# A change to a kernel

A Trainium2 kernel in Tile. Each change is traced through the code before it is run; then its result is given, and at the end why.

## The inputs

From the reference program:

~~~python
D_MODEL = 1024
BATCH = 1
SEQ = 1024
DEPTH = 2
GRID_W = 64
EPS = 1e-6
ROPE_THETA = 10000.0
Q_BLOCK = 128
MLA_HEADS = 6
MLA_NOPE = 64
MLA_ROPE = 32
MLA_V = 64
MLA_QK = MLA_NOPE + MLA_ROPE
Q_LORA = 256
KV_LORA = 128
MLA_WIDTH = MLA_HEADS * MLA_V
NA_HEADS = 6
NA_DIM = 64
NA_WIDTH = NA_HEADS * NA_DIM
NA_KR_MAX = 8
NA_KC = 16
DIFF_HEADS = 4
DIFF_QK = 32
DIFF_V = 2 * DIFF_QK
DIFF_WIDTH = DIFF_HEADS * DIFF_V
MIX_WIDTH = MLA_WIDTH + NA_WIDTH + DIFF_WIDTH
IN_SIZES = (Q_LORA, KV_LORA, MLA_ROPE, 3 * NA_WIDTH, 3 * DIFF_WIDTH, MLA_WIDTH, NA_WIDTH, DIFF_WIDTH)
N_IN = sum(IN_SIZES)
IN_SPLITS = tuple(sum(IN_SIZES[:i + 1]) for i in range(len(IN_SIZES) - 1))
kernel_name = "hybrid_mla_natten_diff_encoder"
_drawn_inputs = setup_inputs
def setup_inputs(seed: int = 0) -> dict:
    key = jax.random.key(seed)
    ks = jax.random.split(key, 24)
    f32 = jnp.float32
    L = DEPTH
    def nrm(k, shape, s):
        return jax.random.normal(k, shape, f32) * s
    def gain(k, shape):
        return 1.0 + 0.05 * jax.random.normal(k, shape, f32)
    return {
        "x": jax.random.normal(ks[0], (BATCH, SEQ, D_MODEL), f32),
        "c": jax.random.normal(ks[1], (BATCH, D_MODEL), f32),
        "ada_w": nrm(ks[2], (L, D_MODEL, 3 * D_MODEL), 0.5 * D_MODEL ** -0.5),
        "ada_b": nrm(ks[3], (L, 3 * D_MODEL), 0.02),
        "norm_g": gain(ks[4], (L, D_MODEL)),
        "w_in": nrm(ks[5], (L, D_MODEL, N_IN), D_MODEL ** -0.5),
        "q_lat_g": gain(ks[6], (L, Q_LORA)),
        "w_uq": nrm(ks[7], (L, Q_LORA, MLA_HEADS * MLA_QK), Q_LORA ** -0.5),
        "kv_lat_g": gain(ks[8], (L, KV_LORA)),
        "w_ukv": nrm(ks[9], (L, KV_LORA, MLA_HEADS * (MLA_NOPE + MLA_V)), KV_LORA ** -0.5),
        "mla_q_g": gain(ks[10], (L, MLA_QK)),
        "mla_k_g": gain(ks[11], (L, MLA_QK)),
        "na_q_g": gain(ks[12], (L, NA_DIM)),
        "na_k_g": gain(ks[13], (L, NA_DIM)),
        "na_rpb": nrm(ks[14], (L, NA_HEADS, 2 * NA_KR_MAX - 1, 2 * NA_KC - 1), 0.1),
        "diff_q_g": gain(ks[15], (L, DIFF_QK)),
        "diff_k_g": gain(ks[16], (L, DIFF_QK)),
        "lam_q1": nrm(ks[17], (L, DIFF_QK), 0.1),
        "lam_k1": nrm(ks[18], (L, DIFF_QK), 0.1),
        "lam_q2": nrm(ks[19], (L, DIFF_QK), 0.1),
        "lam_k2": nrm(ks[20], (L, DIFF_QK), 0.1),
        "subln_g": gain(ks[21], (L, DIFF_V)),
        "w_out": nrm(ks[22], (L, MIX_WIDTH, D_MODEL), MIX_WIDTH ** -0.5),
    }
def setup_inputs(seed=0):
    import zlib
    import numpy as np
    out = dict(_drawn_inputs(seed))
    spreads = {}
    factors = {'ada_b': 4.734,
     'norm_g': 7.898,
     'q_lat_g': 8.0,
     'w_uq': 4.107,
     'kv_lat_g': 8.0,
     'mla_q_g': 8.0,
     'mla_k_g': 8.0,
     'na_q_g': 8.0,
     'na_k_g': 8.0,
     'na_rpb': 8.0,
     'diff_q_g': 8.0,
     'diff_k_g': 8.0,
     'lam_q1': 8.0,
     'lam_k1': 8.0,
     'lam_q2': 8.0,
     'lam_k2': 8.0,
     'subln_g': 8.0}
    for name, (base, spread) in spreads.items():
        noise = np.random.default_rng([zlib.crc32(name.encode()), seed]).standard_normal(out[name].shape)
        drawn = base * np.exp(spread * noise) if base else spread * noise
        out[name] = __import__('jax').numpy.asarray(drawn.astype(out[name].dtype))
    for name, factor in factors.items():
        out[name] = (out[name] * factor).astype(out[name].dtype)
    return out
~~~

## The kernel

This version passes the check below. Parts that the changes do not touch are left out, as marked.

~~~python
import math
from contextlib import ExitStack
from functools import partial
import numpy as np
import concourse.bass as bass
import concourse.tile as tile
from concourse import mybir
from concourse.masks import make_identity
from concourse._compat import with_exitstack
F32 = mybir.dt.float32
F32R = mybir.dt.float32r
AF = mybir.ActivationFunctionType
ALU = mybir.AluOpType
AX = mybir.AxisListType
S = 1024
D = 1024
NT = 8
EPS = 1e-6
NEG = -1.0e30
N_IN = 3360
C_LAT, C_NA, C_DIFF, C_GATE = 0, 416, 1568, 2336
MLA_H, NA_H, DIFF_H = 6, 6, 4
OPT = dict(
    T=2,
    hl=(1, 3, 5, 7, 9, 11, 13, 15),
    na=dict(lead=4, tlead=6, ahead=3, delay=0.0, step=0.0),
    late=((0, 8, 0, 12, 4), (0, 0, 0, 8, 0)),
    next=dict(banks="FOFOFOFO", lo=(0, 1, 2, 3)),
    norms=(((0, 2), "V"), ((2, 2), "G")), ropes=((0, 2), (2, 2)), nas=(4, 5), vafter=2,
    gate=dict(plan=(6,) * 8 + (3, 2, 3, 3) * 34, turn=(2, 3, 4, 6), stage=(1, 2, 3, 4), defer=1, ev="A"),
    mla=dict(order="nkqKQ", lat="V", p=3, lead=6, setup=0.0, ahead=2, delay=0.0, step=0.0, fstep=0.0, vlag=0.0),
    wo=dict(lead=13.0, step=1.4, dve=()),
)
NA_CHUNKS = [(0, 2), (0, 3), (1, 3), (2, 3), (3, 3), (4, 3), (5, 3), (6, 2)]
@with_exitstack
def hybrid_encoder_kernel(
    ctx: ExitStack,
    tc: tile.TileContext,
    x: bass.AP,
    c: bass.AP,
    ada_w: bass.AP,
    ada_b: bass.AP,
    norm_g: bass.AP,
    w_in: bass.AP,
    q_lat_g: bass.AP,
    w_uq: bass.AP,
    kv_lat_g: bass.AP,
    w_ukv: bass.AP,
# ... lines 49 to 65 left out
    depth: int = 2,
    taps: dict | None = None,
):
    nc = tc.nc
    V, A, G, PE = nc.vector, nc.scalar, nc.gpsimd, nc.tensor
    taps = taps or {}
    A.preload_act_table_set("natural_log_exp_and_others")
    cp = ctx.enter_context(tc.tile_pool(name="cp", bufs=1))
    bp = ctx.enter_context(tc.tile_pool(name="bp", bufs=1))
    ps_s = ctx.enter_context(tc.tile_pool(name="ps_s", bufs=2, space=bass.MemoryType.PSUM))
    ps_1 = ctx.enter_context(tc.tile_pool(name="ps_1", bufs=2, space=bass.MemoryType.PSUM))
    dp = ctx.enter_context(tc.tile_pool(name="dp", bufs=1, space=bass.MemoryType.DRAM))
    xmid = dp.tile([S, D], F32, name="xmid")
    nk_d = dp.tile([128, 8, 384], F32, name="nk_d")
    v_d = dp.tile([8, 128, 6, 128], F32, name="v_d")
    wq_d = dp.tile([128, 3072], F32, name="wq_d")
    rpb_pk = dp.tile([depth * NA_H * 15 + 3, 31], F32, name="rpb_pk")
    rpb_rep = dp.tile([depth * NA_H, 129 * 512], F32, name="rpb_rep")
    count = [0]
    def T(pool, tag, shape, dt=F32, bufs=1):
        count[0] += 1
        return pool.tile(shape, dt, tag=tag, name=f"{tag}_{count[0]}", bufs=bufs)
    class Ring:
        def __init__(self, views):
            self.views, self.i = views, 0
        def __call__(self):
            self.i += 1
            return self.views[(self.i - 1) % len(self.views)]
    def pbig(dt=F32):
        return T(bp, "Pb", [128, 4096], dt)
    def cut(t, *spans):
        return Ring([t[:, a:b] for a, b in spans])
    def rawtile(shape, dt=F32):
        return T(bp, "raw", shape, dt, bufs=2)
    def psS():
        return T(ps_s, "S", [128, 1024], F32, bufs=2)
    def psT():
        return T(ps_1, "T", [128, 512], F32, bufs=OPT["T"])
    def psF():
        return T(ps_1, "F", [128, 512], F32, bufs=1) if OPT["T"] < 3 else psT()
    def psO():
        return T(ps_1, "O", [128, 512], F32, bufs=1)
    def f(ap):
        return ap.bitcast(F32)
    def tap(name, ap):
        if name in taps:
            nc.sync.dma_start(taps[name], ap)
    def copy_act(o, i, scale=1.0):
        A.activation(o, i, AF.Copy, scale=scale)
    ident = T(cp, "ident", [128, 128])
# ... lines 116 to 122 left out
    one = T(cp, "one", [128, 1])
# ... lines 124 to 126 left out
    def token_tiles(ap):
        return ap.rearrange("(r g c) d -> g r c d", g=8, c=8)
# ... lines 129 to 135 left out
    A.activation(ssb, csb, AF.Exp, scale=-1.0)
# ... lines 137 to 139 left out
    hT, hparts = [None, None], [None, None]
    def new_hT():
        for th in range(2):
            if th == 0:
                hparts[0] = [(0, T(bp, "R0", [128, 8, 2, 512], F32R), 8)]
            else:
                hparts[1] = [(4 * i, T(bp, f"R1{i}", [128, 4, 2, 512], F32R), 4) for i in range(2)]
            hT[th] = [t[:, k] for _, t, n in hparts[th] for k in range(n)]
    n1 = [T(bp, t, [128, 3, 1024]) for t in ("n1q", "n1k", "n1v")]
    x0 = [t[:, i] for t in n1 for i in range(3)]
    aux = x0.pop(2)
    stage = [T(bp, "nl", [128, 3328]), T(bp, "nd", [128, 6144])]
    wraw = [rawtile([128, 1024]) for _ in range(2)] + [T(cp, "t4", [128, 1024]), stage[0][:, 2048:3328]]
    wraw = [t[:, 0:832].rearrange("p (k n) -> p k n", k=2) for t in wraw]
    stage = [stage[0][:, i * 1024:(i + 1) * 1024] for i in range(2)] + [stage[1][:, i * 1024:(i + 1) * 1024] for i in range(6)]
# ... lines 155 to 160 left out
    vT = [T(cp, f"vT{l}", [128, 48]) for l in range(depth)]
    mod = [T(cp, f"mod{l}", [128, 24]) for l in range(depth)]
    AT = [T(cp, f"AT{l}", [128, 8]) for l in range(depth)]
    def vec_a(l):
        vr = T(cp, "t2", [128, 640])[0:32, 0:128]
        nc.sync.dma_start(vr[0:24], ada_b[l].rearrange("(a b) -> a b", b=128))
        nc.sync.dma_start(vr[24:32], norm_g[l].rearrange("(a b) -> a b", b=128))
        pv = psT()
        PE.transpose(pv[:, 0:32], vr, ident[0:32, 0:32])
        V.tensor_copy(vT[l][:, 0:32], pv[:, 0:32])
    def vec_b(l):
        vr = T(cp, "t2", [128, 640])[0:8, 0:128]
# ... lines 173 to 179 left out
        for r0, src in ((5, na_q_g), (6, na_k_g), (7, subln_g)):
            for e in range(2):
                nc.sync.dma_start(vr[r0:r0 + 1, e * 64:(e + 1) * 64], src[l:l + 1])
        pv = psO()
        PE.transpose(pv[:, 0:8], vr, ident[0:8, 0:8])
        t = vT[l]
        V.tensor_copy(t[:, 32:40], pv[:, 0:8])
        V.tensor_mul(t[:, 40:41], t[:, 37:38], t[:, 38:39])
# ... lines 188 to 193 left out
    def ada_src(l, j0, nb):
        return ada_w[l].rearrange("(p k) n -> p k n", k=8)[:, :, j0 * 128:(j0 + nb) * 128]
    def ada_scale(l, j=slice(0, 8)):
        V.scalar_tensor_tensor(AT[l][:, j], mod[l][:, 8:16][:, j], 1.0, vT[l][:, 24:32][:, j], ALU.add, ALU.mult)
    def ada_load(i):
        raws = [araw() for _ in range(2)]
        for b in range(2):
            nc.sync.dma_start(raws[b], ada_src(0, 2 * i + 8 * b, 2))
        return raws
    def ada_first(i, raws):
        pm = psO()
        for b in range(2):
            for k in range(2):
                for g in range(4):
                    PE.matmul(pm[g * 32:g * 32 + 32, b * 256:(b + 1) * 256], ssp[:, g * 2 + k], raws[b][:, g * 2 + k],
                              start=(k == 0), stop=(k == 1), skip_group_check=True)
        copy_act(arow, pm)
        pm = psO()
        for j in range(4):
            PE.matmul(pm[:, j:j + 1], arow[:, j * 128:(j + 1) * 128], one, start=True, stop=True)
        for b in range(2):
            js = slice(2 * i + 8 * b, 2 * i + 8 * b + 2)
            V.tensor_tensor(mod[0][:, js], pm[:, 2 * b:2 * b + 2], vT[0][:, js], ALU.add)
        ada_scale(0, slice(2 * i, 2 * i + 2))
    def ada_late(l, j, raw):
        src = ada_src(l, j, 1)
        acc = T(cp, "acc", [128, 128], bufs=2)
        for k in range(8):
            if k % 4 == 0:
                nc.sync.dma_start(raw[:, k:k + 4], src[:, k:k + 4])
            if k == 0:
                V.tensor_scalar(acc, raw[:, 0], ssb[:, 0:1], None, ALU.mult)
            else:
                V.scalar_tensor_tensor(acc, raw[:, k], ssb[:, k:k + 1], acc, ALU.mult, ALU.add)
        pm = psO()
        PE.matmul(pm[:, 0:1], acc, one, start=True, stop=True)
        V.tensor_tensor(mod[l][:, j:j + 1], pm[:, 0:1], vT[l][:, j:j + 1], ALU.add)
    def rstd_newton(dst, ss, n, width):
        w = T(cp, "t2", [128, 640])
        v, y, t = w[:, 0:width], w[:, 128:128 + width], w[:, 256:256 + width]
        V.tensor_scalar(v, ss, 1.0 / n, EPS, ALU.mult, ALU.add)
        A.activation(y, v, AF.Ln)
        A.activation(y, y, AF.Exp, scale=-0.5)
        V.tensor_tensor(t, y, y, ALU.mult)
        V.tensor_tensor(t, t, v, ALU.mult)
        V.tensor_scalar(t, t, -0.5, 1.5, ALU.mult, ALU.add)
        V.tensor_tensor(dst, y, t, ALU.mult)
    def rms_scale(st):
        V.tensor_scalar(st[:, 1:2], st[:, 0:1], 1.0 / D, EPS, ALU.mult, ALU.add)
        A.activation(st[:, 2:3], st[:, 1:2], AF.Ln)
        A.activation(st[:, 2:3], st[:, 2:3], AF.Exp, scale=-0.5)
        V.scalar_tensor_tensor(st[:, 3:4], st[:, 2:3], st[:, 1:2], st[:, 2:3], ALU.mult, ALU.mult)
        V.tensor_scalar(st[:, 3:4], st[:, 3:4], -0.5, 1.5, ALU.mult, ALU.add)
        V.tensor_tensor(st[:, 4:5], st[:, 2:3], st[:, 3:4], ALU.mult)
    def norm_tile(l, tt, xt, xr, hbuf):
        h = hbuf.rearrange("p (k n) -> p k n", k=8)
        st = T(cp, "st", [128, 8], bufs=2)
        A.activation(h, xt.rearrange("p (k n) -> p k n", k=8), AF.Square, accum_out=st[:, 0:1])
        rms_scale(st)
        V.tensor_scalar(xr, xt, st[:, 4:5], None, ALU.mult)
        for k0 in (0, 4):
            ps = psT().rearrange("p (k n) -> p k n", k=4)
            for k in range(4):
                PE.transpose(ps[:, k], xr[:, (k0 + k) * 128:(k0 + k + 1) * 128], ident)
            for k in range(4):
                j = k0 + k
                A.activation(h[:, j], ps[:, k], AF.Identity, bias=mod[l][:, j:j + 1], scale=AT[l][:, j:j + 1])
        th, tq = tt // 4, tt % 4
        for k0, t, n in hparts[th]:
# ... lines 263 to 265 left out
            V.tensor_tensor(lo, h[:, k0:k0 + n], f(hi), ALU.subtract)
    def load_block(l, kp, c0, n, piece, raw=None, o=512, loaded=False, act=False, lo=()):
        raw = rawtile([128, 2, 512]) if raw is None else raw
        pieces = []
        if not loaded:
            nc.sync.dma_start(raw[:, :, 0:n], w_rows(l, kp, c0, n))
        for kk in range(2):
            p = piece()
            if act:
                copy_act(p[:, 0:n], raw[:, kk, 0:n])
            else:
                V.tensor_copy(p[:, 0:n], raw[:, kk, 0:n])
            (V if 2 * kp + kk in lo else G).tensor_tensor(p[:, o:o + n], raw[:, kk, 0:n], f(p[:, 0:n]), ALU.subtract)
            pieces.append((p[:, 0:n], p[:, o:o + n]))
        return pieces
    def load_chunk(l, c0, n, piece, raws=(None,) * 4, loaded=(), **kw):
        pieces = []
        for kp in range(4):
            pieces += load_block(l, kp, c0, n, piece, raws[kp], loaded=kp in loaded, **kw)
        return pieces
    def w_rows(l, kp, c0, n):
        return w_in[l, kp * 256:(kp + 1) * 256, c0:c0 + n].rearrange("(k p) n -> p k n", p=128)
    vec_a(0)
    w_sg = T(bp, "sg", [128, 8, 1024], F32R)
    w_ring = Ring([w_sg[:, i] for i in range(8)])
    w_first = [[None] * 8]
    def start_rms(tt):
        st = T(cp, "st", [128, 8], bufs=2)
        A.activation(psS(), x0[tt], AF.Square, accum_out=st[:, 0:1])
        rms_scale(st)
        V.tensor_scalar(x0[tt], x0[tt], st[:, 4:5], 0.0, ALU.mult, ALU.add)
    def start_turn(th, k):
        ps = psF() if k % 3 == 2 else psT()
        for t in range(4):
            PE.transpose(ps[:, t * 128:(t + 1) * 128], x0[th * 4 + t][:, k * 128:(k + 1) * 128], ident)
        copy_act(stage[k].rearrange("p (g r c) -> p g r c", g=8, c=8)[:, :, th * 8:th * 8 + 8],
                 ps.rearrange("p (r g c) -> p g r c", g=8, c=8))
    def start_mod(th, k):
        h = stage[k][:, th * 512:(th + 1) * 512]
        A.activation(hT[th][k][:, 0], h, AF.Identity, bias=mod[0][:, k:k + 1], scale=AT[0][:, k:k + 1])
        A.activation(h, h, AF.Identity, bias=mod[0][:, k:k + 1], scale=AT[0][:, k:k + 1])
        (G if (th * 8 + k) in OPT['hl'] else V).tensor_tensor(hT[th][k][:, 1], h, f(hT[th][k][:, 0]), ALU.subtract)
    def start_project(k, tts):
        w = w_first[0]
        for tt in tts:
            hi, lo = (hT[tt // 4][k][:, i, tt % 4 * 128:(tt % 4 + 1) * 128] for i in range(2))
            PE.matmul(banks[tt], hi, w[k][0], start=(k == 0), stop=False)
            PE.matmul(banks[tt], hi, w[k][1], start=False, stop=False)
            PE.matmul(banks[tt], lo, w[k][0], start=False, stop=(k == 7))
    for tt in range(8):
        nc.sync.dma_start(x0[tt], x_n[tt])
        start_rms(tt)
        if tt % 4 == 3:
            for k in range(8):
                start_turn(tt // 4, k)
    for i in range(4):
        raws = ada_load(i)
        w_first[0][2 * i:2 * i + 2] = load_block(0, i, C_LAT, 416, w_ring, wraw[i], act=True)
        ada_first(i, raws)
        if i == 0:
            new_hT()
            banks = [psS(), psS()]
            banks = [s[:, a:a + 416] for s in banks for a in (0, 512)] + [b()[:, 0:416] for b in (psT, psT, psF)]
        for k in (2 * i, 2 * i + 1):
            for th in (1, 0):
                start_mod(th, k)
            start_project(k, (4, 5, 6, 0, 1, 2, 3))
    vec_b(0)
    banks.append(psO()[:, 0:416])
    for k in range(8):
        start_project(k, (7,))
    ropet = T(cp, "rope", [128, 8, 32])
    for t in range(8):
        src = rope[:, t].rearrange("(r g c) n -> r c g n", r=2, c=8)
        for r in range(2):
            nc.scalar.dma_start(ropet[t * 16 + r * 8:t * 16 + r * 8 + 8], src[r])
    cmask = T(cp, "cmask", [128, 24])
    rmask = T(cp, "rmask", [128, 16])
    def na_masks():
        rm = T(cp, "t2", [128, 640])[:, 0:32]
        cm = lambda o, *ap: bass.AP(tensor=colmask.tensor, offset=colmask.offset + o, ap=[list(i) for i in ap])
        nc.sync.dma_start(cmask, cm(8 * 64, (0, 16), (64, 8), (1, 24)))
        for half in range(2):
            nc.sync.dma_start(rm[half * 64:(half + 1) * 64], cm(half * (48 * 64 + 32), (128, 8), (0, 8), (1, 32)))
        G.tensor_copy(rmask, rm.rearrange("p (j two) -> p j two", two=2)[:, :, 0])
    def rpb_pack():
        for i in range(depth):
            nc.scalar.dma_start(rpb_pk[i * NA_H * 15:(i + 1) * NA_H * 15], na_rpb[i, :, :, 48:79].rearrange("h a b -> (h a) b"))
        nc.scalar.dma_start(rpb_pk[depth * NA_H * 15:], na_rpb[0, 0, 0:3, 48:79])
    def rpb_copies(i):
        base, pk = rpb_rep[i], rpb_pk[i * 15:i * 15 + 1]
        for c, n, run in ((0, 7, 513), (7, 1, 536)):
            dst = bass.AP(tensor=base.tensor, offset=base.offset + 513 * c, ap=[[8 * 512 + 31, 16], [513, n], [1, run]])
            src = bass.AP(tensor=pk.tensor, offset=pk.offset, ap=[[0, 16], [0, n], [1, run]])
            nc.scalar.dma_start(dst, src)
    late = [(0, j) for j in range(16, 24)] + [(1, j) for j in range(24) if depth > 1]
    late_raw, evicted = [None], [None]
    def late_step(n=1):
        for _ in range(n):
            if late:
                if late_raw[0] is None:
                    late_raw[0] = Ring([T(cp, "t4", [128, 8, 128])])
                if evicted[0] is None:
                    ada_late(*late.pop(0), late_raw[0]())
                else:
                    with tc.issue_after(evicted[0].ins):
                        ada_late(*late.pop(0), late_raw[0]())
    for l in range(depth):
        lam_init = 0.8 - 0.6 * math.exp(-0.3 * l)
# ... lines 375 to 379 left out
        piece = Ring([Wsg[:, i] for i in range(8)] + [Wpb[:, i] for i in range(4)])
        piece.i = 8 * len(w_first)
        gpiece = Ring([Wpb[:, i] for i in range(4)])
        def proj_chunk(c0, n, evict, side=None, piece=piece, o=512, steps=8, banks=()):
            pieces = w_first.pop() if w_first else load_chunk(l, c0, n, piece, o=o)
            for tt in range(8):
                th, tq = tt // 4, tt % 4
# ... lines 387 to 397 left out
        def sumsq(ps, n, dsts, there=False):
            sq = ps if there else T(cp, "t2", [128, 640])
            ins = A.activation(sq[:, 0:n], ps, AF.Square)
            for lo_, hi_, w, dst in dsts:
                V.tensor_reduce(dst, sq[:, lo_:hi_].rearrange("p (g w) -> p g w", w=w), AX.X, ALU.add)
            return ins
# ... lines 404 to 406 left out
        def ev_lat(tt, ps):
            evicted[0] = V.tensor_copy(nlat[:, tt], ps)
            sq = T(cp, "t2", [128, 640])
            for i, (a, b) in enumerate(((0, 256), (256, 384), (384, 416))):
                A.activation(sq[:, a:b], ps[:, a:b], AF.Square, accum_out=st_lat[:, i, tt:tt + 1])
        st_d = T(cp, "st_d", [128, 8, 16])
        def ev_dqk(tt, ps):
            evicted[0] = V.tensor_copy(nd[:, tt, 0:512], ps)
            ins = sumsq(ps, 512, [(0, 512, 32, st_d[:, tt])])
            if tt >= 2:
                with tc.issue_after(ins.ins):
                    rpb_copies(l * NA_H + tt - 2)
            elif tt == 0 and l == 0:
                with tc.issue_after(ins.ins):
                    rpb_pack()
# ... lines 422 to 431 left out
        for i, (a, b) in ((1, (256, 384)), (0, (0, 128)), (0, (128, 256))):
            src = nlat[:, :, a:b]
            G.tensor_tensor(src, src, rs_lat[:, i].unsqueeze(2).to_broadcast([128, 8, b - a]), ALU.mult)
        def rope_table(dst, gain, scale):
            cosb, sinb = ropet[:, :, 0:16], ropet[:, :, 16:32]
            for i, (tb, col, s) in enumerate(((cosb, 0, scale), (cosb, 16, scale), (sinb, 0, scale), (sinb, 16, -scale))):
                gcol = gain[:, col:col + 16].unsqueeze(1).to_broadcast([128, 8, 16])
                V.scalar_tensor_tensor(dst[:, :, i * 16:(i + 1) * 16], tb, s, gcol, ALU.mult, ALU.mult)
        def rope_apply(eng, dst, src, tb, tmp, shape):
            m = shape
            cb = tb[:, :, 0:32].unsqueeze(2).to_broadcast([128, 8, m, 32])
            sb = tb[:, :, 32:64].unsqueeze(2).to_broadcast([128, 8, m, 32])
            t1, t2 = tmp
            eng.tensor_tensor(t1, src, cb, ALU.mult)
            eng.tensor_tensor(t2, src, sb, ALU.mult)
            eng.tensor_tensor(dst[..., 0:16], t1[..., 0:16], t2[..., 16:32], ALU.add)
            eng.tensor_tensor(dst[..., 16:32], t1[..., 16:32], t2[..., 0:16], ALU.add)
# ... lines 449 to 462 left out
        def latent_t(kc):
            pt = psS()
            for t in range(8):
                PE.transpose(pt[:, t * 128:(t + 1) * 128], nlat[:, t, kc * 128:(kc + 1) * 128], ident)
            return pt
# ... lines 468 to 484 left out
        def k_norm():
            V.tensor_tensor(st_k, st_k, st_lat[:, 2].unsqueeze(2).to_broadcast([128, 8, 6]), ALU.add)
            rstd_newton(rs_k.rearrange("p a b -> p (a b)"), st_k.rearrange("p a b -> p (a b)"), 96, 48)
            nc.sync.dma_start(nk_d, nk_t)
# ... lines 489 to 507 left out
        def ev_dv(tt, ps):
            copy_act(nd[:, tt, 512:768], ps)
# ... lines 510 to 514 left out
        def rope_src(side, h0, n):
            return nd[:, :, side * 256 + h0 * 64:side * 256 + (h0 + n) * 64].rearrange("p t (m d) -> p t m d", d=32)
# ... lines 517 to 533 left out
        def chain(fn):
            if chained[0] is None:
                ins = fn()
            else:
                with tc.issue_after(chained[0]):
                    ins = fn()
            chained[0] = ins.ins
        obox = {}
        events = []
        def at(key, *fns):
            for fn in fns:
                events.append((key, len(events), fn))
        def run_events():
            for _, _, fn in sorted(events, key=lambda e: e[:2]):
                fn()
            events.clear()
        def transpose_plain(src_cols, dst, n, act):
            pt = psT()
            for i in range(n):
                ins = PE.transpose(pt[:, i * 128:(i + 1) * 128], src_cols(i), ident)
            pv = pt[:, 0:n * 128].rearrange("p (k n) -> p k n", n=128)
            if act:
                copy_act(dst, pv)
            else:
                V.tensor_copy(dst, pv)
            return ins
        def transpose_split(src_cols, hi4, lo4, n):
            pt = psT()
            for i in range(n):
                PE.transpose(pt[:, i * 128:(i + 1) * 128], src_cols(i), ident)
            pv = pt[:, 0:n * 128].rearrange("p (k n) -> p k n", n=128)
            copy_act(hi4, pv)
            V.tensor_tensor(lo4, pv, f(hi4), ALU.subtract)
# ... lines 567 to 586 left out
        def diff_form(h, i):
# ... lines 588 to 590 left out
            box = {}
            def stage():
                box["st"] = env["st"]()
                st = box["st"].rearrange("p (t a b d) -> p t a b d", t=8, a=2, b=2)
                s1 = src[:, :, m].unsqueeze(2).to_broadcast([128, 8, 2, 32])
                hi = st[:, :, 0] if side == 0 else st[:, :, :, 0]
                lo = st[:, :, 1] if side == 0 else st[:, :, :, 1]
                V.tensor_copy(hi, s1)
                G.tensor_tensor(lo, s1, f(hi), ALU.subtract)
            def turn(th):
                if th == 0:
                    env["f"][h, side, m] = env["fr"]()
                ps = psT()
                def pe():
                    for t in range(4):
                        c = (th * 4 + t) * 128
                        ins = PE.transpose(ps.bitcast(F32R)[:, t * 128:(t + 1) * 128], box["st"][:, c:c + 128], identr)
                    return ins
                chain(pe)
                copy_act(env["f"][h, side, m][:, th * 512:(th + 1) * 512], ps)
                env["turned"] += th
            return stage, turn
        class DiffItem:
            def __init__(self, i):
                self.h, self.qt = i // 8, i % 8
                self.o = slice(64 * (i % 2), 64 * (i % 2) + 64)
                self.stt = T(cp, "sm", [128, 8], bufs=8)
            def scores(self, m):
                h, stt = self.h, self.stt
                q, k = env["f"][h, 0, m], env["f"][h, 1, m]
                ps = psS()
                def pe():
                    for a in range(2):
                        ins = PE.matmul(ps[:, a * 512:(a + 1) * 512], q[:, self.qt * 128:(self.qt + 1) * 128],
                                        k[:, a * 512:(a + 1) * 512], start=True, stop=True)
                    return ins
                chain(pe)
                V.tensor_reduce(stt[:, m:m + 1], ps, AX.X, ALU.max, negate=True)
                p = env["p1"][h] if m else env["p0"][h]()
                A.activation(p, ps.rearrange("p (k n) -> p k n", k=8), AF.Exp, bias=stt[:, m:m + 1],
                             accum_out=stt[:, 2 + m:3 + m])
                V.reciprocal(stt[:, 4 + m:5 + m], stt[:, 2 + m:3 + m])
                if m == 0:
                    G.tensor_scalar(p, p, stt[:, 4:5], 0.0, ALU.mult, ALU.add)
                    self.p = p
                else:
                    V.tensor_tensor(stt[:, 5:6], stt[:, 5:6], env["nlam"], ALU.mult)
                    V.scalar_tensor_tensor(self.p, p, stt[:, 5:6], self.p, ALU.mult, ALU.add)
            def turn(self):
                self.pt = env["pt"]()
                for kh in range(2):
                    ps = psT()
                    def pe():
                        for i in range(4):
                            ins = PE.transpose(ps[:, i * 128:(i + 1) * 128], self.p[:, kh * 4 + i], ident)
                        return ins
                    chain(pe)
                    copy_act(self.pt[:, kh * 4:kh * 4 + 4], ps.rearrange("p (k n) -> p k n", n=128))
        def diff_values(pair):
            v = nd[:, :, 512 + pair[0].h * 64:576 + pair[0].h * 64]
            qs = slice(pair[0].qt // 2 * 128, (pair[0].qt // 2 + 1) * 128)
            def pe():
                for k in range(8):
                    for it in pair:
                        ins = PE.matmul(env["O"][it.o, qs], v[:, k], it.pt[:, k], start=(k == 0), stop=(k == 7),
                                        skip_group_check=True)
                return ins
            chain(pe)
        def diff_norm(h):
            A.activation(env["tmp"][0], env["O"], AF.Square)
        def diff_norm2(h):
            y, O, e = env["tmp"][0], env["O"], h % 2
            own, other = slice(64 * e, 64 * e + 64), slice(64 - 64 * e, 128 - 64 * e)
            pss = psT()
            chain(lambda: PE.matmul(pss, blk, y, start=True, stop=True))
            A.activation(y, pss, AF.Ln, bias=epst, scale=1.0 / 64)
            A.activation(y, y, AF.Exp, scale=-0.5)
            V.tensor_tensor(y[own], O[own], y[own], ALU.mult)
            z = T(cp, "t2", [128, 640])[:, 0:512]
            V.tensor_tensor(z[own], O[other], y[other], ALU.mult)
            g = sg[own, 6 + h // 2].rearrange("p (t two n) -> p two t n", two=2, n=128)
            for half, w in ((e, y), (1 - e, z)):
                G.tensor_tensor(g[:, half], g[:, half], w[own].rearrange("p (t n) -> p t n", n=128), ALU.mult)
        sg = T(bp, "sg", [128, 8, 1024])
        gw = {}
        def gate_weights(j):
            raw = env["raw"].rearrange("p (k n) -> p k n", k=8)
            c0 = C_GATE + j * 128
            nc.sync.dma_start(raw, w_in[l, :, c0:c0 + 128].rearrange("(k p) n -> p k n", p=128))
            gw[j] = []
            for half in range(2):
                w = gpiece().rearrange("p (l k n) -> p l k n", l=2, k=4)
                V.tensor_copy(w[:, 0], raw[:, half * 4:half * 4 + 4])
                G.tensor_tensor(w[:, 1], raw[:, half * 4:half * 4 + 4], f(w[:, 0]), ALU.subtract)
                gw[j].append(w)
        def gate_unit(j, th):
# ... lines 687 to 706 left out
            else:
                G.tensor_tensor(g, g, w, ALU.mult)
            yield True
        def gate_stream(order):
            gate_weights(order[0])
            for i, j in enumerate(order):
                if i + 1 < len(order):
                    gate_weights(order[i + 1])
                else:
                    while env["turned"] < 4 * DIFF_H:
                        yield True
                    nq_weights()
                for th in range(2):
# ... lines 720 to 722 left out
        def gates(n):
            due[0] += n
            if due[1]:
                due[1] -= 1
                return
            while due[0] > 0:
                due[0] -= 1
                end = next(stream, stream)
                if end is stream or end:
                    due[1] = OPT["gate"]["defer"] - 1
                    return
        st_n = T(cp, "st_d", [128, 8, 16])[:, 0:6].rearrange("p a b -> p (a b)").rearrange("p (a b) -> p a b", b=12)
        rs_n = T(cp, "rs_d", [128, 8, 16])[:, 0:6].rearrange("p a b -> p (a b)").rearrange("p (a b) -> p a b", b=12)
        n1 = {}
        def nq_weights():
            n1["q"] = T(bp, "n1q", [128, 8, 384])
            raws = n1["q"].rearrange("p t n -> p (t n)").rearrange("p (i k n) -> p i k n", k=2, n=256)
            places = [t[:, i * 512:(i + 1) * 512] for t in env["st"].views for i in range(2)]
            places += [Wp[:, i * 512:(i + 1) * 512] for i in range(4)]
            n1["w"] = load_chunk(l, C_NA, 256, Ring(places), [raws[:, i] for i in range(4)], o=256)
        def nq_unit(tt):
            th, ts_ = tt // 4, slice(tt % 4 * 128, (tt % 4 + 1) * 128)
            ps = (psT if env["done"] else psF)()[:, 0:256]
            for k in range(8):
                for i, (a, b) in enumerate(((0, 0), (0, 1), (1, 0))):
                    chain(partial(PE.matmul, ps, hT[th][k][:, a, ts_], n1["w"][k][b], start=(k == 0 and i == 0),
                                  stop=(k == 7 and i == 2)))
                    if (k, i) != (7, 2):
                        yield
            V.tensor_copy(n1["q"][:, tt, 0:256], ps)
            sumsq(n1["q"][:, tt, 0:256], 256, [(0, 256, 64, st_n[:, tt, 0:4])])
            yield True
        env, due = diff_setup(), [0, 0]
        stream = gate_stream((6, 7, 0, 1, 2, 3, 4, 5))
        items = [DiffItem(i) for i in range(8 * DIFF_H)]
        forms_of = [[diff_form(h, i) for i in range(4)] for h in range(DIFF_H)]
        plan = list(OPT["gate"]["plan"])
        for i in range(4):
            stage, turn = forms_of[0][i]
            stage()
            gates(plan.pop(0))
            turn(0)
            gates(plan.pop(0))
            turn(1)
        n = len(items)
        for i in range(-1, n + 1):
            q, nxt = i % 8, forms_of[i // 8 + 1] if 0 <= i < 8 * DIFF_H - 8 else None
            if i + 1 < n:
                items[i + 1].scores(0)
            gates(plan.pop(0))
            if i + 1 < n:
                items[i + 1].scores(1)
            gates(plan.pop(0))
            if i > 1 and i % 2 == 0:
                diff_values(items[i - 2:i])
            gates(plan.pop(0))
            if nxt and q in OPT["gate"]["stage"]:
                nxt[OPT["gate"]["stage"].index(q)][0]()
            if 0 <= i < n:
                items[i].turn()
            gates(plan.pop(0))
            if nxt and q in OPT["gate"]["turn"]:
                for th in range(2):
                    nxt[OPT["gate"]["turn"].index(q)][1](th)
            if i > 0 and i % 8 == 0:
                diff_norm(i // 8 - 1)
            if i > 1 and i % 8 == 1:
                diff_norm2(i // 8 - 1)
        gates(16)
        diff_norm2(DIFF_H - 1)
        env["done"] = True
        while next(stream, stream) is not stream:
            pass
        tap(f"sg_{l}", sg)
        if l == 0:
            na_masks()
        Wnd = T(bp, "nd", [128, 6, 1024], F32R)
        nq, nk, nv = n1["q"], T(bp, "n1k", [128, 8, 384]), T(bp, "n1v", [128, 8, 384])
        def ev_nqk(tt, ps):
            evicted[0] = V.tensor_copy(nq[:, tt, 256:384], ps[:, 0:128])
            V.tensor_copy(nk[:, tt], ps[:, 128:512])
            sumsq(ps, 512, [(0, 512, 64, st_n[:, tt, 4:12])])
        def ev_nv(tt, ps):
            copy_act(nv[:, tt], ps)
        if late:
            late_raw[0] = Ring([T(cp, "t4", [128, 8, 128]), nl[:, 2048:3072].rearrange("p (k n) -> p k n", k=8)])
        wide = [Wnd[:, i] for i in range(6)] + [Wpb[:, 2 + i] for i in range(2)]
        proj_chunk(C_NA + 256, 512, ev_nqk, piece=Ring(wide), steps=OPT["late"][l][3])
        evicted[0] = None
        rstd_newton(rs_n.rearrange("p a b -> p (a b)"), st_n.rearrange("p a b -> p (a b)"), 64, 96)
# ... lines 813 to 815 left out
        def na_table(h):
            t = rawtile([128, 768]) if h % 2 else T(cp, "t4", [128, 768])
            tr, te, ti = (t[:, i:i + 384] for i in (0, 384, 0))
            base = rpb_rep[l * NA_H + h]
            src = bass.AP(tensor=base.tensor, offset=base.offset + 7 * 31 + 7, ap=[[512, 128], [31, 16], [1, 24]])
            nc.sync.dma_start(tr.rearrange("p (j y) -> p j y", y=24), src)
            te, ti = (v.rearrange("p (d j x) -> p d j x", d=3, x=8) for v in (te, ti))
            for d in range(3):
                G.tensor_tensor(te[:, d], tr.rearrange("p (j y) -> p j y", y=24)[:, :, d * 8:d * 8 + 8],
                                rmask.unsqueeze(2).to_broadcast([128, 16, 8]), ALU.add)
            G.tensor_tensor(ti, te, cmask.rearrange("p (d x) -> p d x", x=8).unsqueeze(2).to_broadcast([128, 3, 16, 8]), ALU.add)
            return t[:, 384:768], t[:, 0:384]
        def na_forms(h, part=(0, 1)):
            e = h % 2
            hs = slice(h * 64, (h + 1) * 64)
            m, o = (64, 0) if e else (0, 64)
            gq = vT[l][m:m + 64, 40:41]
            q, khi, klo = (forms[:, 3 * e + i] for i in range(3))
            ps_ = slice((h // 2) * 128, (h // 2 + 1) * 128)
            for th in range(2 if 0 in part else 0):
                ns = slice(th * 512, (th + 1) * 512)
                ps = psF()
                for t in range(4):
                    PE.transpose(ps[:, t * 128:(t + 1) * 128], nq[:, th * 4 + t, ps_], ident)
                A.activation(q[m:m + 64, ns], ps[m:m + 64], AF.Copy, scale=gq)
                V.scalar_tensor_tensor(q[o:o + 64, ns], ps[m:m + 64], gq, f(q[m:m + 64, ns]), ALU.mult, ALU.subtract)
            if 1 not in part:
# ... lines 843 to 848 left out
            for th in range(2):
                ns = slice(th * 512, (th + 1) * 512)
                ps = psF()
                for t in range(4):
                    PE.transpose(ps[:, t * 128:(t + 1) * 128], kn[:, th * 4 + t].rearrange("p h d -> p (h d)"), ident)
                copy_act(khi[:, ns], ps)
                V.tensor_tensor(klo[:, ns], ps, f(khi[:, ns]), ALU.subtract)
        def na_item(h, p):
# ... lines 857 to 878 left out
            def second():
                pb = box["p"]
                qs = slice(tq * 128, (tq + 1) * 128)
                transpose_plain(lambda i: pb[:, i * 128:(i + 1) * 128], PTf[qb][:, 0:n, qs], n, True)
            def third():
                if p == 1:
                    obox["na", h] = psO()
                O = obox["na", h][:, p // 2 * 128:(p // 2 + 1) * 128]
                for i in range(3):
                    for t in (p - 1, p):
                        c, m = NA_CHUNKS[t]
                        if i < m:
                            PE.matmul(O[t % 2 * 64:t % 2 * 64 + 64], nv[:, c + i, h * 64:(h + 1) * 64],
                                      PTf[qb][:, i, t % 4 * 128:(t % 4 + 1) * 128], start=(i == 0), stop=(i == m - 1),
                                      skip_group_check=True)
            def finish():
                m = 64 * e
                g = sg[m:m + 64, 3 + h // 2].rearrange("p (t two n) -> p two t n", two=2, n=128)
                for half in range(2):
                    O = obox["na", h][half * 64:half * 64 + 64].rearrange("p (t n) -> p t n", n=128)
                    V.tensor_tensor(g[:, half], g[:, half], O, ALU.mult)
            return first, second, ([third] if p % 2 else []) + ([finish] if p == 7 else [])
        def nv_side(tt):
            nonlocal forms
            if tt == OPT["nas"][0]:
                forms = T(bp, "R0", [128, 8, 1024], F32R)
                na_forms(0, (0,))
            if tt == OPT["nas"][1]:
                na_forms(0, (1,))
# ... lines 908 to 950 left out
        def mla_v(h):
            with ExitStack() as after:
                if h < 2:
                    after.enter_context(tc.issue_after(na_late[0].ins))
                nc.gpsimd.dma_start(mla[f"v{h % 2}"], v_d[:, :, h].rearrange("t p d -> p t d"))
# ... lines 956 to 984 left out
        def mla_kn(h):
            kst = mla["kst"]()
            mla["k", h] = kst
            rk = rs_k[:, :, h:h + 1]
            G.tensor_tensor(kst[:, :, 0:64], mla["nk"][:, :, h * 64:(h + 1) * 64], rk.to_broadcast([128, 8, 64]), ALU.mult)
            G.tensor_tensor(kst[:, :, 64:128].rearrange("p t (a d) -> p t a d", a=2),
                            kper.unsqueeze(2).to_broadcast([128, 8, 2, 32]),
                            rk.unsqueeze(3).to_broadcast([128, 8, 2, 32]), ALU.mult)
        def mla_kt(h, th):
            e = h % 2
            ps = psF()
            for t in range(4):
                PE.transpose(ps[:, t * 128:(t + 1) * 128], mla["k", h][:, th * 4 + t], ident)
            hi, lo = (forms[:, (6, 4)[e] + i, th * 512:(th + 1) * 512] for i in range(2))
            copy_act(hi, ps)
            V.tensor_tensor(lo, ps, f(hi), ALU.subtract)
        def mla_item(h, qt):
# ... lines 1002 to 1006 left out
            def first():
                ps = psS()
                for a in range(2):
                    o, ks = ps[:, a * 512:(a + 1) * 512], slice(a * 512, (a + 1) * 512)
                    PE.matmul(o, qhi[:, ts_], khi[:, ks], start=True, stop=False)
                    PE.matmul(o, qhi[:, ts_], klo[:, ks], start=False, stop=False)
                    PE.matmul(o, qlo[:, ts_], khi[:, ks], start=False, stop=True)
                stt = T(cp, "sm", [128, 8], bufs=8)
                rs = mla["rs_q"][:, h, qt:qt + 1]
                V.tensor_reduce(stt[:, 0:1], ps, AX.X, ALU.max, negate=True)
                V.tensor_tensor(stt[:, 3:4], stt[:, 0:1], rs, ALU.mult)
                p = att_p()
                A.activation(p, ps, AF.Exp, bias=stt[:, 3:4], scale=rs, accum_out=stt[:, 1:2])
                V.reciprocal(stt[:, 2:3], stt[:, 1:2])
                mla["g"] = G.tensor_scalar(p, p, stt[:, 2:3], 0.0, ALU.mult, ALU.add)
                box["p"] = p
            def second():
                if "PT" not in mla:
                    mla["PT"] = {}
                if b not in mla["PT"]:
                    mla["PT"][b] = T(bp, f"R1{b}", [128, 2, 8, 256], F32R)
                PT = mla["PT"][b]
                for kh in range(2):
                    ks = slice(kh * 4, kh * 4 + 4)
                    transpose_split(lambda i: box["p"][:, (kh * 4 + i) * 128:(kh * 4 + i + 1) * 128],
                                    PT[:, 0, ks, qs], PT[:, 1, ks, qs], 4)
            def pv(k):
                if k == 0:
                    box["o"] = psO()[:, 0:256]
                for hl in range(2):
                    PE.matmul(box["o"], mla[f"v{e}"][:, k], mla["PT"][b][:, hl, k], start=(k == 0 and hl == 0), stop=(k == 7 and hl == 1))
            def finish():
                O = box["o"]
                u = T(cp, "t2", [128, 640])[:, 0:256]
                m, o = (64, 0) if e else (0, 64)
                copy_act(u[m:m + 64], O[o:o + 64])
                V.tensor_tensor(u[m:m + 64], O[m:m + 64], u[m:m + 64], ALU.add)
                g = sg[m:m + 64, h // 2, (qt // 2) * 256:(qt // 2 + 1) * 256]
                (V if h == MLA_H - 1 and qt == 7 else G).tensor_tensor(g, g, u[m:m + 64], ALU.mult)
            return first, second, ([partial(pv, k) for k in range(8)] + [finish] if qt % 2 else [])
        wo = {}
        wo_t = {}
        def load_wo(i):
            if i == 0:
                t = T(bp, "n1v", [128, 3, 1024], F32R)
                wo_t["s"] = [t[:, j] for j in range(3)] + mla["free"]
                wo_t["x"] = mla["x"]
            if i == 5:
                t = T(bp, "nl", [128, 3, 1024], F32R)
                wo_t["s"] += [t[:, j] for j in range(3)] + [T(cp, "t4", [128, 1024], F32R)] + mla["free_v"]
            k, raw, (hi, lo) = (4, 5, 6, 7, 3, 0, 1, 2)[i], wo_t["x"][:, i % 2], wo_t["s"][2 * i:2 * i + 2]
            nc.sync.dma_start(raw, w_out[l, k * 128:(k + 1) * 128])
            V.tensor_copy(hi, raw)
            (V if i in OPT["wo"]["dve"] else G).tensor_tensor(lo, raw, f(hi), ALU.subtract)
            wo[k] = (hi, lo)
        def make_gb():
            gb = wo_t["x"][:, 2]
            dg = rawtile([128, 1024])
            ones, dg = dg[:, 0:128], dg[:, 128:1024].rearrange("p (a n) -> p a n", n=128)
            with tc.issue_after(mla["g"].ins):
                G.memset(ones, 1.0)
            for hf in range(2):
                ps = psF()
                for j in range(4):
                    d = dg[:, hf * 3 + j % 4]
                    G.tensor_scalar(d, ident, mod[l][:, 16 + hf * 4 + j:17 + hf * 4 + j], 0.0, ALU.mult, ALU.add)
                    PE.matmul(ps[:, j * 128:(j + 1) * 128], ones, d, start=True, stop=True)
                copy_act(gb[:, hf * 512:(hf + 1) * 512], ps)
        na_tabs, na_late = {}, [None]
        pos = 0
        def h_na(h, p, o):
            def table():
                na_tabs[h] = na_table(h)
            at(p - o["tlead"], table)
            if h:
                at(p - o["lead"], lambda: na_forms(h))
        def h_mla(h, p, o):
            if h == 0:
                at(p - o["lead"] + o["setup"], mla_setup)
            fns = {"n": partial(mla_kn, h), "q": partial(mla_q, h, 0), "k": partial(mla_kt, h, 0), "Q": partial(mla_q, h, 1),
                   "K": partial(mla_kt, h, 1)}
            fns = [fns[i] for i in o["order"]]
            for i, fn in enumerate(fns):
                at(p - o["lead"] + i * o["fstep"], fn)
            at(p + o["vlag"], partial(mla_v, h))
        for kind, heads, make, hook in (("na", NA_H, na_item, h_na),
                                        ("mla", MLA_H, mla_item, h_mla)):
            o = OPT[kind]
            for h in range(heads):
                hook(h, pos, o)
                for qt in range(8):
                    first, second, third = make(h, qt)
                    start = pos - o["ahead"]
                    at(start, first)
                    at(pos + 0.5, second)
                    for i, fn in enumerate(third):
                        at(pos + 0.6 + o["delay"] + (i + 1) * o["step"], fn)
                    pos += 1
        for i in range(7):
            at(pos - OPT["wo"]["lead"] + i * OPT["wo"]["step"], partial(load_wo, i))
        at(pos - 4, make_gb)
        run_events()
        load_wo(7)
        tap(f"mix_{l}", sg)
        gb = wo_t["x"][:, 2]
        ring1 = cut(pbig(), (0, 1024), (1024, 2048), (2048, 3072), (3072, 4096))
        if l + 1 < depth:
            ada_scale(l + 1)
            new_hT()
            w_raw = [wo_t["x"][:, i].rearrange("p (k n) -> p k n", k=2) for i in range(2)] + [None] * 2
            for kp in range(2):
                nc.sync.dma_start(w_raw[kp][:, :, 0:416], w_rows(l + 1, kp, C_LAT, 416))
        for tt in range(8):
            xt = ring1()
            nc.sync.dma_start(xt, x_t[tt] if l == 0 else xm_t[tt])
            ps = psS()
            for half in (1, 0):
                mx = rawtile([128, 2, 4, 128], F32R)
                src = sg[:, half * 4:half * 4 + 4, tt * 128:(tt + 1) * 128]
                V.tensor_copy(mx[:, 0], src)
                G.tensor_tensor(mx[:, 1], src, f(mx[:, 0]), ALU.subtract)
                for k in (3, 0, 1, 2):
                    w = wo[half * 4 + k]
                    first, last = half == 1 and k == 3, half == 0 and k == 2
                    for n in range(2):
                        o, ns = ps[:, n * 512:(n + 1) * 512], slice(n * 512, (n + 1) * 512)
# ... lines 1133 to 1143 left out
        if l + 1 < depth:
            w_sg = T(bp, "sg", [128, 8, 1024], F32R)
            w_first = [load_chunk(l + 1, C_LAT, 416, Ring([w_sg[:, i] for i in range(8)]), w_raw, loaded=range(2), lo=OPT["next"]["lo"])]
_INS = ["x", "c", "ada_w", "ada_b", "norm_g", "w_in", "q_lat_g", "w_uq", "kv_lat_g", "w_ukv", "mla_q_g", "mla_k_g",
        "na_q_g", "na_k_g", "na_rpb", "diff_q_g", "diff_k_g", "lam_q1", "lam_k1", "lam_q2", "lam_k2", "subln_g",
        "w_out"]
def constants():
    inv = np.float32(10000.0) ** (-np.arange(0, 32, 2, dtype=np.float32) / np.float32(32))
    ang = np.arange(S, dtype=np.float32)[:, None] * inv.astype(np.float32)[None, :]
    t = np.concatenate([np.cos(ang), np.sin(ang)], axis=1).astype(np.float32)
    rope = np.ascontiguousarray(t.reshape(8, 128, 32).transpose(1, 0, 2))
    cq, ck = np.arange(64)[:, None], np.arange(64)[None, :]
    start = np.clip(cq - 8, 0, 48)
    m = np.where((ck >= start) & (ck < start + 16), 0.0, NEG).astype(np.float32)
    cs, sn = np.cos(ang).T.astype(np.float32), np.sin(ang).T.astype(np.float32)
    ropeq = np.ascontiguousarray(np.concatenate([np.ones((64, S), np.float32), cs, cs, -sn, sn], axis=0))
    return rope, ropeq, np.ascontiguousarray(np.concatenate([m, m], axis=0))
def host_arrays(inputs):
    arrays = {}
    for name in _INS:
        a = np.asarray(inputs[name])
        if name == "x":
            a = a[0]
        if name == "na_rpb":
            a = np.pad(a, ((0, 0), (0, 0), (0, 0), (48, 48)))
        arrays[name] = np.ascontiguousarray(a)
    arrays["rope_t"], arrays["ropeq"], arrays["colmask"] = constants()
    return arrays
def kernel(**inputs):
# ... lines 1173 to 1176 left out
    for name, a in host_arrays(inputs).items():
        arrays[f"in_{name}_dram"] = a
        args.append(nc.dram_tensor(f"in_{name}_dram", a.shape, F32, kind="ExternalInput").ap())
    args.append(nc.dram_tensor("out_0_dram", (S, D), F32, kind="ExternalOutput").ap())
# ... lines 1181 to 1185 left out
~~~

## The check

Each version is built for the chip and then run in the instruction-level simulator with its race detector on. The run must end, and the outputs must be finite and agree with the reference within bounds. A version can fail by a data race, a semaphore race, a deadlock, NaN or inf, wrong values, a read of memory that it has not written, or a refusal by the build. The simulator fills memory that was never written with NaN and refuses most reads of bytes that still belong to an earlier tile. Tile gives a tile its slot at its first write; tiles of one tag take their slots in the order in which the code first writes them, while other ready work may be reordered; a deadlock over slots is found when the kernel is built. The race detector takes semaphore waits and drains, with what follows from them, as order. Queue order serves between TensorE's matmuls and transposes, except in the row-tile case below; on another engine it does not order a compute instruction's write after an earlier compute instruction's read, whatever the distance. It also counts as data races, when nothing orders them, two engines on one PSUM bank and 32-partition quadrant, reads included; two matmuls from different row tiles of one tiling mode into one bank and quadrant; and two Pool instructions in which different Q7 cores both read or both write the same 16 partitions, the cores being counted from each operand's start partition. A wait on an engine's compute instruction covers its earlier compute instructions. Most reads of SBUF or PSUM bytes last written under another tensor's name are refused, padding included.

## Change 1, to the kernel above

~~~diff
--- before.py
+++ after.py
@@ -27,7 +27,7 @@
     late=((0, 8, 0, 12, 4), (0, 0, 0, 8, 0)),
     next=dict(banks="FOFOFOFO", lo=(0, 1, 2, 3)),
     norms=(((0, 2), "V"), ((2, 2), "G")), ropes=((0, 2), (2, 2)), nas=(4, 5), vafter=2,
-    gate=dict(plan=(6,) * 8 + (3, 2, 3, 3) * 34, turn=(2, 3, 4, 6), stage=(1, 2, 3, 4), defer=1, ev="A"),
+    gate=dict(plan=(6,) * 8 + (3, 2, 3, 3) * 34, turn=(2, 3, 4, 6), stage=(1, 2, 3, 5), defer=1, ev="A"),
     mla=dict(order="nkqKQ", lat="V", p=3, lead=6, setup=0.0, ahead=2, delay=0.0, step=0.0, fstep=0.0, vlag=0.0),
     wo=dict(lead=13.0, step=1.4, dve=()),
 )
@@ -225,9 +225,15 @@
                 V.tensor_scalar(acc, raw[:, 0], ssb[:, 0:1], None, ALU.mult)
             else:
                 V.scalar_tensor_tensor(acc, raw[:, k], ssb[:, k:k + 1], acc, ALU.mult, ALU.add)
-        pm = psO()
-        PE.matmul(pm[:, 0:1], acc, one, start=True, stop=True)
-        V.tensor_tensor(mod[l][:, j:j + 1], pm[:, 0:1], vT[l][:, j:j + 1], ALU.add)
+        late_end()
+        late_acc.append((l, j, acc))
+    late_acc = []
+    def late_end():
+        if late_acc:
+            l, j, acc = late_acc.pop()
+            pm = psO()
+            PE.matmul(pm[:, 0:1], acc, one, start=True, stop=True)
+            V.tensor_tensor(mod[l][:, j:j + 1], pm[:, 0:1], vT[l][:, j:j + 1], ALU.add)
     def rstd_newton(dst, ss, n, width):
         w = T(cp, "t2", [128, 640])
         v, y, t = w[:, 0:width], w[:, 128:128 + width], w[:, 256:256 + width]
@@ -291,7 +297,10 @@
     w_first = [[None] * 8]
     def start_rms(tt):
         st = T(cp, "st", [128, 8], bufs=2)
-        A.activation(psS(), x0[tt], AF.Square, accum_out=st[:, 0:1])
+        if tt % 2:
+            V.tensor_tensor_reduce(psS(), x0[tt], x0[tt], 1.0, 0.0, ALU.mult, ALU.add, st[:, 0:1])
+        else:
+            A.activation(psS(), x0[tt], AF.Square, accum_out=st[:, 0:1])
         rms_scale(st)
         V.tensor_scalar(x0[tt], x0[tt], st[:, 4:5], 0.0, ALU.mult, ALU.add)
     def start_turn(th, k):
@@ -302,8 +311,8 @@
                  ps.rearrange("p (r g c) -> p g r c", g=8, c=8))
     def start_mod(th, k):
         h = stage[k][:, th * 512:(th + 1) * 512]
-        A.activation(hT[th][k][:, 0], h, AF.Identity, bias=mod[0][:, k:k + 1], scale=AT[0][:, k:k + 1])
-        A.activation(h, h, AF.Identity, bias=mod[0][:, k:k + 1], scale=AT[0][:, k:k + 1])
+        V.tensor_scalar(h, h, AT[0][:, k:k + 1], mod[0][:, k:k + 1], ALU.mult, ALU.add)
+        copy_act(hT[th][k][:, 0], h)
         (G if (th * 8 + k) in OPT['hl'] else V).tensor_tensor(hT[th][k][:, 1], h, f(hT[th][k][:, 0]), ALU.subtract)
     def start_project(k, tts):
         w = w_first[0]
@@ -320,7 +329,7 @@
                 start_turn(tt // 4, k)
     for i in range(4):
         raws = ada_load(i)
-        w_first[0][2 * i:2 * i + 2] = load_block(0, i, C_LAT, 416, w_ring, wraw[i], act=True)
+        w_first[0][2 * i:2 * i + 2] = load_block(0, i, C_LAT, 416, w_ring, wraw[i])
         ada_first(i, raws)
         if i == 0:
             new_hT()
@@ -770,24 +779,24 @@
             if i + 1 < n:
                 items[i + 1].scores(0)
             gates(plan.pop(0))
+            if nxt and q in OPT["gate"]["stage"]:
+                nxt[OPT["gate"]["stage"].index(q)][0]()
+            if i > 1 and q == 1:
+                diff_norm2(i // 8 - 1)
             if i + 1 < n:
                 items[i + 1].scores(1)
             gates(plan.pop(0))
             if i > 1 and i % 2 == 0:
                 diff_values(items[i - 2:i])
+                if q == 0:
+                    diff_norm(i // 8 - 1)
             gates(plan.pop(0))
-            if nxt and q in OPT["gate"]["stage"]:
-                nxt[OPT["gate"]["stage"].index(q)][0]()
             if 0 <= i < n:
                 items[i].turn()
             gates(plan.pop(0))
             if nxt and q in OPT["gate"]["turn"]:
                 for th in range(2):
                     nxt[OPT["gate"]["turn"].index(q)][1](th)
-            if i > 0 and i % 8 == 0:
-                diff_norm(i // 8 - 1)
-            if i > 1 and i % 8 == 1:
-                diff_norm2(i // 8 - 1)
         gates(16)
         diff_norm2(DIFF_H - 1)
         env["done"] = True
@@ -1060,6 +1069,7 @@
             (V if i in OPT["wo"]["dve"] else G).tensor_tensor(lo, raw, f(hi), ALU.subtract)
             wo[k] = (hi, lo)
         def make_gb():
+            late_end()
             gb = wo_t["x"][:, 2]
             dg = rawtile([128, 1024])
             ones, dg = dg[:, 0:128], dg[:, 128:1024].rearrange("p (a n) -> p a n", n=128)
@@ -1111,6 +1121,7 @@
         gb = wo_t["x"][:, 2]
         ring1 = cut(pbig(), (0, 1024), (1024, 2048), (2048, 3072), (3072, 4096))
         if l + 1 < depth:
+            late_end()
             ada_scale(l + 1)
             new_hT()
             w_raw = [wo_t["x"][:, i].rearrange("p (k n) -> p k n", k=2) for i in range(2)] + [None] * 2
~~~

### Trace

**Step 1, the hunks in order.**
- `OPT["gate"]`: the last `stage` entry goes from 4 to 5; `turn` is unchanged.
- `ada_late`: the matmul and the `mod` write move into `late_end`, one call later, with `late_acc` holding `(l, j, acc)`. Touches tag `acc` (bufs 2), bank `O` and `mod[l]`.
- `start_rms`: odd tiles square and sum on Vector into `psS()`.
- `start_mod`: the affine goes in place on Vector, then a ScalarE copy gives the high part.
- First `load_block`: the high part is copied by Vector rather than ScalarE.
- Diff loop: the stage call and `diff_norm2` move ahead of `scores(1)`; `diff_norm` moves right after `diff_values`.
- `late_end()` is added in `make_gb` and before `ada_scale(l + 1)`.

**Step 2, stage and turn.** Does a later stage overwrite a view before its transpose? `nq_weights` needs eight places: `for t in env["st"].views for i in range(2)` plus four from `Wp`, so the ring has two views. Head 1, i = 1: form 0 takes view 0. i = 2: form 1 takes view 1, then form 0 turns. i = 3: form 2 takes view 0 after that turn, then form 1 turns. i = 4: form 2 turns. i = 5: form 3 takes view 1, last read at i = 3. i = 6: form 3 turns. Every `box["st"]` exists before its turn. The last head (i = 17 to 22) runs alike, and `turned` reaches 16 at i = 22 as before, so `nq_weights` cannot take the views earlier. Item 24's scores are issued at i = 23. The sources in `diff_form` are partly left out.

**Step 3, deferred `acc` slots.** Can two buffers block? Call 1 writes acc A and leaves it pending. Call 2 writes acc B, then `late_end` matmuls A. Call 3 needs A's slot, whose last reader was issued in call 2. Middle and late calls repeat this with one pending. The last one holds one slot and nobody asks for a third. `late_end` unpacks its own `l, j, acc`, so it adds to the right column with the right `vT`.

**Step 4, missing columns.** `late` has 8 + 24 = 32 entries. Layer 0's steps sum to 0+8+0+12+4 = 24, giving (0,16..23) and (1,0..15). The pending one is (1,15). Layer 0's `make_gb` reads `mod[0][:, 16..23]`, whose last, (0,23), is flushed by the call for (1,0). (1,15) is flushed by `late_end()` at the top of `make_gb`, before `ada_scale(1)` reads columns 8..15. Layer 1 has eight steps, (1,16..23); (1,23) is pending until its own `make_gb` flushes it, ahead of `d = ... mod[l][:, 16 + ...]`. With one pending at most, a single pop is enough. The call after `run_events` finds an empty list.

**Step 5, bank O at the new site.** Is an attention accumulator live there? pos ends at 48 + 48 = 96, so `make_gb` has key 92. The `pv` and `finish` events of item 91 (qt = 3, odd) have key 91.6 and are all complete in issue order; item 93's come at 93.6. No `O` tile straddles 92. The NA tiles end far earlier. Inside `proj_chunk` (partly left out) `psO()` is called at the same places as before, only without the first in each layer. `issue_after(evicted[0].ins)` puts edges on Vector only, toward an instruction already issued, so no cycle arises.

**Step 6, `start_rms`.** Are the operands legal? Output fp32 in PSUM, 4096 bytes over two banks; the Trainium skill's PSUM page allows 4-byte Vector writes there. Both inputs are the same SBUF slice, so they share a start quadrant. The arguments read scale 1.0, scalar 0.0, multiply, add, accumulator `st[:, 0:1]`, giving the sum of squares that `rms_scale` divides by D. The accumulator is written before `rms_scale` reads it, an edge Tile tracks. The scratch tile is read by nobody, and `S` slots pass on through tile releases. The builder's exact signature is not printed; this is a residual risk.

**Step 7, `start_mod`.** Does the subtraction still see matching values? h becomes h·AT + mod in place over an identical range; the overlap is total and not shifted, so the two-port hazard of a partly overlapping copy does not arise. Then `copy_act(hT[th][k][:, 0], h)` rounds to F32R, and h − hi follows. Formerly the two activations gave the same pair. Both pointer scalars are fp32 [128,1]. `AT[0]` and `mod[0]` for k = 2i, 2i+1 are written by `ada_first(i)` before the loop over k, at i = 0 (k 0,1), i = 1 (k 2,3), i = 2 (k 4,5) and i = 3 (k 6,7). `wraw[3]` sits in columns 2048:3328 of `nl`, clear of stages 0 and 1 in 0:2048. The affine may round twice instead of once, an fp32-level difference.

**Step 8, `load_block`.** With `act` false, Vector copies `raw` into the F32R piece and Pool subtracts; all SBUF, same bytes written first. It closes.

**Step 9, `diff_norm` timing.** i = 8: `diff_values(items[6:8])` finishes head 0, then `A.activation(env["tmp"][0], env["O"], AF.Square)`. i = 16 and 24 alike; i = 32 has q = 0 and takes items 30, 31. i = 0 is excluded by `i > 1`. `diff_norm2` runs at i = 9, 17, 25, before `diff_values` at i = 10 restarts `O`; head 3 is done after the loop.

**Step 10, does `tmp[0]` meet a new writer?** `diff_setup` is left out. The window now adds the third and fourth gate calls and `items[8].turn()`. Item 8's `pt` must survive until `diff_values` at i = 10, while the old code wrote `tmp[0]` after that turn, so an alias there would already destroy it. Gate calls were within the old window as well. Nothing printed shows a collision.

**Step 11, gate values.** Is row 6 of `sg` ready when norm2(0) multiplies it? Gate steps issued by then: 48 + 10·11 + 3 = 161. A unit is 24 products if it resembles `nq_unit`, so the first two end near 50. For head 2 at i = 25 there are 337 against about 100. The body of `gate_unit` is partly left out, but the margin is wide.

**Step 12, PE chain and `T` bank.** norm2's matmul needs y from ScalarE, issued in the previous iteration, and a `T` slot whose earlier users have readers already issued. `t2` for z likewise follows released users. Every edge points backward, so no slot cycle forms. The plan still pops four entries per trip.

**Step 13, forecast.** No fault was followed to a failure. The riskiest new access is the deferred read of `acc` with its `O` bank write in `make_gb`; it is closed by `late_end()` standing first there at key 92, between the 91.6 and 93.6 events. Remaining doubt lies in the `tensor_tensor_reduce` call form and left-out aliases. The version is expected to pass.

Verdict before the run: it passes the check (chance of passing: 86 in 100).

### Result

The version passed the check. It also gave the right result on a Trainium2 chip.

## Why change 1 passed

A near version read memory that it had not written, or went out of bounds:

~~~text
RuntimeError: Attempt to read data for sbuf tensor mod1_21_113 (id: 26) accessed memory that's uninitialized
~~~

From that version to this one:

~~~diff
--- before.py
+++ after.py
@@ -1070,4 +1070,5 @@
             wo[k] = (hi, lo)
         def make_gb():
+            late_end()
             gb = wo_t["x"][:, 2]
             dg = rawtile([128, 1024])
~~~

The deferral leaves one column of `mod` pending after every `ada_late`, because each `ada_late` calls `late_end()` before appending its own entry. `late` has 8 + 24 = 32 entries. Layer 0 consumes 0+8+0+12+4 = 24 and layer 1 the last eight, `(1, 16)` to `(1, 23)`. After `(1, 23)` no further `ada_late` comes, and the `late_end()` before `ada_scale(l + 1)` stands under `if l + 1 < depth`, so it never runs in layer 1. Only the `late_end()` that opens `make_gb` writes column 23 of `mod[1]`. `make_gb` then reads columns 16 to 23 through `mod[l][:, 16 + hf * 4 + j:17 + hf * 4 + j]`, the last at `hf` 1, `j` 3.

The near version lacks that line, and its run refused a read of `mod1_21_113` as uninitialized. The message names the tensor and not the column; by the count it is very likely column 23. Layer 0 would have survived: `(0, 23)` is flushed by the call for `(1, 0)`, and `(1, 15)` by the call before `ada_scale(1)`.

The deciding rule, that written bytes must precede the read, comes from the check and the message; the missing write follows from the code. Tile orders recorded accesses and cannot supply a write that is issued later or never.

The trace in hindsight. Step 4 decided it: it counted 32 entries, 24 then 8, and left `(1, 23)` to layer 1's `make_gb`, the read that failed in the near version. Step 13 ranks the same line highest but argues from bank `O` and the keys 91.6, 92 and 93.6; the near run shows that the line's essential work is writing the pending column. Steps 2, 5, 10 and 11 rest partly on left-out lines (`diff_form`, `proj_chunk`, `diff_setup`, `gate_unit`), and step 11 assumes 24 products per gate unit. The pass settles the doubts on the `tensor_tensor_reduce` call form and on aliases of `tmp[0]`.

To carry over. When a write is deferred to the next call of the same helper, count the entries per layer and find, for the last entry of the last layer, the unconditional flush that precedes its first reader.
